# A change to a kernel

A Trainium2 kernel in raw Bass. Each change is traced through the code before it is run; then its result is given, and at the end why.

## The inputs

From the reference program:

~~~python
D_MODEL = 1024
BATCH = 1
SEQ = 512
DEPTH = 2
CTX_LEN = 256
GRID_W = 64
EPS = 1e-6
MLSTM_HEADS = 4
MLSTM_HEAD_DIM = D_MODEL // 8
MLSTM_WIDTH = MLSTM_HEADS * MLSTM_HEAD_DIM
MLSTM_CHUNK = 128
FORGET_BIAS = 4.0
SGU_GROUPS = 4
SGU_WIDTH = D_MODEL // 4
SGU_CHUNK = 128
CONV_WIDTH = D_MODEL // 4
CONV_K = 31
MIX_WIDTH = MLSTM_WIDTH + SGU_WIDTH + CONV_WIDTH
FFN_HIDDEN = int(math.ceil(8 * D_MODEL / 3 / 256)) * 256
Q_OFF = 0
K_OFF = MLSTM_WIDTH
V_OFF = 2 * MLSTM_WIDTH
O_OFF = 3 * MLSTM_WIDTH
GATE_OFF = 4 * MLSTM_WIDTH
SGU_OFF = GATE_OFF + 4 * MLSTM_HEADS
CONV_OFF = SGU_OFF + 2 * SGU_WIDTH
IN_COLS = CONV_OFF + 2 * CONV_WIDTH
HEAD_DIM = 64
PLE_DIM = 256
ROPE_THETA = 10000.0
BLOCK = 128
N_MIXERS = 3
LN_EPS = 1e-5
DEEPNORM_ALPHA = (2 * DEPTH) ** 0.25
DEEPNORM_BETA = (8 * DEPTH) ** -0.25
A_GROUPS = ((128, 1), (512, 4), (2048, 16))
A_HEADS = D_MODEL // HEAD_DIM
A_WIDTH = A_HEADS * HEAD_DIM
A_IN = 3 * len(A_GROUPS) * A_WIDTH + A_WIDTH
def setup_inputs(seed=0):
    out = dict(first_inputs(seed))
    for name, value in second_inputs(seed + 1).items():
        if name != "x":
            out[name + "_2"] = value
    return out
def setup_inputs(seed=0):
    import zlib
    import numpy as np
    out = dict(_drawn_inputs(seed))
    spreads = {}
    factors = {'norm1_g': 6.718,
     'mlstm_g': 21.536,
     'sgu_ln_g': 8.0,
     'sgu_ln_b': 8.0,
     'sgu_b': 8.0,
     'conv_b': 8.0,
     'conv_ln_g': 27.886,
     'conv_ln_b': 30.295,
     'norm2_g': 8.0,
     'final_g': 3.489,
     'b_sinks_2': 21.867}
    for name, (base, spread) in spreads.items():
        noise = np.random.default_rng([zlib.crc32(name.encode()), seed]).standard_normal(out[name].shape)
        drawn = base * np.exp(spread * noise) if base else spread * noise
        out[name] = jnp.asarray(drawn.astype(out[name].dtype))
    for name, factor in factors.items():
        out[name] = (out[name] * factor).astype(out[name].dtype)
    return out
~~~

## The kernel

This version passes the check below. Parts that the changes do not touch are left out, as marked.

~~~python
import numpy as np
import concourse.bass as bass
from concourse import mybir
from contextlib import ExitStack
FP32 = mybir.dt.float32
FP32R = mybir.dt.float32r
ALU = mybir.AluOpType
ACT = mybir.ActivationFunctionType
P = 128
D = 1024
KT = D // P
SEQ, CTX = 512, 256
# ... lines 13 to 39 left out
HP = AH // 2
A_TILES = 10
N_A = DEPTH * LAYER_TILES
N_AOUT = N_A + A_TILES * HP
N_PLE = (N_AOUT + KT, N_AOUT + 2 * KT + 3 + 2 * HP + KT)
N_B = N_PLE[0] + KT
N_BQZ = N_B + 3
# ... lines 47 to 53 stand in the diff
    if n < N_A:
        return not SV_P <= n % LAYER_TILES < U_P and not O_P <= n % LAYER_TILES < N_IN
    if n < N_AOUT:
        return (n - N_A) % A_TILES == 9
    if n < N_B:
        return True
    if n < N_BQZ:
        return False
    if n < N_BOUT:
        return n - N_BQZ in B_Z
# ... lines 64 to 102 left out
PIECES = ((2, 2, 2, 2, 2, 2, 2, 2, 2, 0, 0, 0), (1, 1, 1, 1, 1, 1, 2, 2, 2, 0, 0, 0))
def pieces_per_tile(l):
    return 3 if l == 0 else 2
def tiles_finished(l, t):
    done = lambda u: sum(PIECES[l][0:u]) // pieces_per_tile(l)
    return range(U_P + done(t), U_P + done(t + 1))
# ... lines 109 to 115 left out
def width(l, p=None):
    return T if l == 0 or (p is not None and K_P <= p < Q_P) else SEQ
def ranges(w):
    return [(0, SEQ), (SEQ, T)] if w == T else [(0, SEQ)]
def build_program(nc, xT, cT, cb_d, pc_d, fin_d, srow_d, consts_d, sguw_d, wg_d, wmod_d, win_d, wout_d, wgu_d, wdn_d,
                  b2_d, bmask_d, p_d, wa_d, wao_d, pleg_d, plep_d, wbk_d, wbqz_d, wbo_d, out_d):
    cursor = [nc.sbuf_base + (-nc.sbuf_base) % 64]
    addr_of = {}
    def place(name, shape, dt=FP32, addr=None):
        size = 4
        for s in shape[1:]:
            size *= s
        if addr is None:
            addr = cursor[0]
            cursor[0] += size + (-size) % 32
        assert addr + size <= nc.sbuf_usable_end, (name, addr + size, nc.sbuf_usable_end)
        addr_of[name] = addr
        return nc.alloc_sbuf_tensor_at(name, shape, dt, offset=addr)
    stack = ExitStack()
    with stack:
        def sem(name):
            return stack.enter_context(nc.semaphore(name))
        raw = [place(f"raw{i}", [P, KT * P]) for i in range(RING)]
        w_hi = [place(f"w_hi{i}", [P, KT, P], FP32R) for i in range(2)]
        w_lo = [place(f"w_lo{i}", [P, KT, P], FP32R, addr=addr_of[f"raw{i}"]) for i in range(RING)]
        Z = place("Z", [P, 4, T])
# ... lines 142 to 151 left out
        mskr = place("mskr", [P, 2, P], FP32R, addr=addr_of["mskd"])
# ... lines 153 to 191 left out
        srow = place("srow", [P, N_SROW], addr=addr_of["TH"])
        SVT = place("SVT", [P, NJ, 256], addr=addr_of["qfm"])
        GT = place("GT", [P, 2, T], addr=addr_of["qfm"] + NJ * 256 * 4)
        at = lambda name, i: addr_of[name] + 4 * D * i
        slot = lambda i: work + 4 * D * (i + 1)
        chk = place("chk", [P, 4, P], addr=addr_of["Ks"])
        cz = place("cz", [P, KT, 32], addr=addr_of["YC"] + 16 * D)
        cz2 = place("cz2", [P, KT, 32], addr=addr_of["wgh"])
        modt = {m: place(f"modt{m}", [P, KT, P], addr=a) for m, a in
                [(T_FIRST + 8 * j + i, at("X", i) if i < 6 else addr_of[("Ug", "ST0")[i - 6]]) for j in range(3) for i in range(8)]
                + [(i, at("XL", i) if i < 6 else slot(i - 6)) for i in range(T_FIRST)]
                + [(40 + i, at("kfm", i)) for i in range(6)] + [(46 + i, at("ktm", i)) for i in range(2)]}
        cb = place("cb", [P, 2, D], addr=addr_of["vtm"])
        cprod = place("cprod", [P, D], addr=addr_of["vtm"] + 8 * D)
        modv = {i: place(f"modv{i}", [P, D], addr=addr_of["vtm"] + (4 * i - 4) * D) for i in range(4, 8)}
        cbt = place("cbt", [P, 2, D], addr=addr_of["vtm"] + 20 * D)
        MT = place("MT", [P, T], addr=work)
        SQ = [[place(f"SQ{q}{i}", [P, T], addr=(addr_of["Z"] + i * T * 4, addr_of[f"modv{4 + i}"])[q]) for i in range(2)] for q in range(2)]
        SS = [place(f"SS{q}", [P, T], addr=(addr_of["Z"] + 2 * T * 4, addr_of["cprod"])[q]) for q in range(2)]
        MU = place("MU", [P, T], addr=addr_of["Z"] + 2 * T * 4)
        ri, rf, rb, rm = (place(f"row{i}", [8, T], addr=addr_of["tho"] + i * T * 4) for i in range(4))
        r2 = place("row4", [8, T], addr=addr_of["vtm"])
        RP = place("RP", [P, T], FP32R, addr=addr_of["tho"] + T * 4)
        NUM = [place(f"NUM{e}", [P, HEADS, P + 1], addr=addr_of["YC"] + e * 4 * (HEADS * (P + 1) + 4)) for e in range(2)]
        XF = place("XF", [P, KT, T], addr=addr_of["XH"])
        EP = [place(f"EP{i}", [P, HEADS, P], addr=addr_of["X"] + i * 4 * HEADS * P) for i in range(2 * NJ)]
        grow = place("grow", [16, T], addr=addr_of["Z"] + 3 * T * 4)
        HH = place("HH", [P, 8, T], FP32R, addr=work)
        HL = place("HL", [P, 8, T], FP32R, addr=work + 8 * T * 4)
        PS = stack.enter_context(nc.psum_tensor("PS", [P, 8, 512], FP32))
# ... lines 222 to 244 left out
        s_split = sem("weights_split")
        s_tile = sem("gemm_tile_done")
        s_evac = sem("gemm_tile_evacuated")
# ... lines 248 to 268 left out
        s_xl = sem("operand_split")
# ... lines 270 to 275 left out
        s_tre = sem("transposed_evacuated")
# ... lines 277 to 330 left out
        def split_weights(pool, s, dyn=0, k=KT):
# ... lines 332 to 335 left out
            for half in range(2):
# ... lines 337 to 341 left out
                pool.tensor_tensor(lo, src, hi.bitcast(FP32), ALU.subtract).then_inc(s_split, 1)
        def split_lower(pool, s, made, held=None):
# ... lines 344 to 346 left out
            if held is not None:
                pool.wait_ge(s_lnd, held)
            for half in range(2):
# ... lines 350 to 352 left out
                pool.tensor_tensor(w_lo[s % RING][:, ks, :], src, w_hi[s % 2][:, ks, :].bitcast(FP32), ALU.subtract).then_inc(s_split, 1)
        def gemm_step(pe, s, i, rh, rl, w, k):
            hi, lo = w_hi[s % 2][:, i, :], w_lo[s % RING][:, i, :]
            for a, b in ranges(w):
                pe.matmul(acc(s)[:, a:b], hi, rh[:, i, a:b], start=i == 0, stop=False)
                pe.matmul(acc(s)[:, a:b], hi, rl[:, i, a:b], start=False, stop=False)
            for a, b in ranges(w):
                last = pe.matmul(acc(s)[:, a:b], lo, rh[:, i, a:b], start=False, stop=i == k - 1)
            if i == k - 1:
                last.then_inc(s_tile, 1)
        def gemm_tile(pe, s, rh, rl, w, dyn=0, k=KT, ready=None):
            pe.wait_ge(s_split, 2 * s + 1 + 2 * dyn)
            if s >= 2:
                pe.wait_ge(s_evac, s - 1 + dyn)
            for i in range(k):
                if i == k // 2:
                    pe.wait_ge(s_split, 2 * s + 2 + 2 * dyn)
                if ready:
                    ready(i)
                gemm_step(pe, s, i, rh, rl, w, k)
# ... lines 373 to 376 left out
        def first_tiles(pe, s, rh, rl, w, sem, done, k0=0, k1=KT, between=None):
            if k0 == 0:
                pe.wait_ge(s_split, 2 * s + 4)
                if s >= 2:
                    pe.wait_ge(s_evac, s)
            last = KT - 3
            for i in range(k0, min(k1, last)):
                if between:
                    between(i)
                pe.wait_ge(sem, done + i + 1)
                for e in range(2):
                    gemm_step(pe, s + e, i, rh, rl, w, KT)
            if k1 == KT:
                for e in range(2):
                    for i in range(last, KT):
                        pe.wait_ge(sem, done + i + 1)
                        gemm_step(pe, s + e, i, rh, rl, w, KT)
        b2_at = addr_of["tri"]
# ... lines 395 to 400 left out
        bmask = place("bmask", [P, 7 * P], addr=addr_of["B2"])
        KB = place("KB", [P, 2, SEQ], addr=addr_of["B2"] + 7 * P * 4)
        YH2 = place("YH2", [P, KT, SEQ], FP32R)
        YL2 = place("YL2", [P, KT, SEQ], FP32R)
# ... lines 405 to 407 left out
        PB = [place(f"PB{i}", [P, 7, P], addr=addr_of["PT"] + i * 7 * P * 4) for i in range(2)]
        PWL = place("PWL", [P, 2 * KT, P], FP32R, addr=addr_of["PT"])
        PWR = place("PWR", [P, 2 * KT, P], addr=addr_of["PT"])
        PWH = place("PWH", [P, 2 * KT, P], FP32R, addr=addr_of["PT"] + 2 * KT * P * 4)
        ZS = place("ZS", [P, SEQ])
        QS = place("QS", [P, 2, SEQ])
        PL = place("PL", [P, 2, SEQ], FP32R)
        PH = place("PH", [P, 2, SEQ], FP32R, addr=addr_of["QS"])
        smax = place("smax", [P, 2, 4])
        ssum = place("ssum", [P, 2, 4])
        esink = place("esink", [P, 2, 4])
        X2 = place("X2", [P, KT, SEQ], addr=addr_of["XH"])
# ... lines 420 to 430 stand in the diff
        s_ex = sem("attention_exp_made")
        s_pn = sem("attention_probabilities_made")
        s_pt = sem("attention_probabilities_transposed")
        s_pth = sem("attention_probabilities_copied")
        s_pv = sem("attention_values_done")
# ... lines 436 to 448 left out
        K_ROPE = 3 * HP
        V_EVENT = 20 + 3 * HP
        def a_at(e, t):
            return N_A + A_TILES * e + t
# ... lines 453 to 463 left out
        def second_sp(sp, load, tile_of):
            with sp.Fori(0, HP // 2) as i:
                for t in range(2 * A_TILES):
                    load(N_A + t, tile_of(wa_d, 2 * A_TILES * i + t), 2 * A_TILES * i)
            def out_and_ple(l, s, w):
                for u in range(KT):
# ... lines 470 to 473 left out
                    load(s + u, w[u])
                with sp.Fori(0, 2) as i:
                    for u in range(4):
                        load(N_PLE[l] + u, tile_of(pleg_d[l], 4 * i + u), 4 * i)
            out_and_ple(0, N_AOUT, wao_d)
# ... lines 479 to 487 stand in the diff
                sp.dma_start(out_d[:, u], X2[:, u]).then_inc(s_out, 16)
            sp.wait_ge(s_out, 16 * KT)
        def second_pool(pool):
            def out_and_ple(l, s):
                for u in range(2 * KT):
# ... lines 493 to 500 left out
            with pool.Fori(0, HP // 2) as i:
                for t in range(2 * A_TILES):
                    split_weights(pool, N_A + t, 2 * A_TILES * i)
            out_and_ple(0, N_AOUT)
            for t in range(3):
                split_weights(pool, N_B + t)
            for kv in range(2):
                with pool.Fori(0, HP // 4) as i:
                    for u in range(4):
                        split_weights(pool, N_BQZ + 8 * kv + u, 4 * i)
            out_and_ple(1, N_BOUT)
        def second_pe(pe):
            def transpose_v(event, src, strided):
                pe.wait_ge(s_tre, event)
                for j in range(NX):
                    part = src[:, j:SEQ:4] if strided else src[:, j * P:(j + 1) * P]
# ... lines 517 to 524 stand in the diff
                    pe.wait_ge(s_evac, n + 1)
                    transpose_v(20 + 3 * e + g, Z[:, n % 4, 0:SEQ], g > 0)
            def a_scores(e, r):
                qk = QK[e % 2]
                if r == 0:
                    pe.wait_ge(s_rope, 3 * e + 3)
                if NX * e + r:
                    pe.wait_ge(s_sm, 2 * (NX * e + r))
                for b in range(NX):
                    k0 = P * max(b - 1, 0)
                    for h in range(2):
                        hs = slice(64 * h, 64 * h + 64)
                        pe.matmul(PS[32 * b:32 * b + 32, 4 + h, 0:2 * P], qk[hs, 0, P * b + r:P * (b + 1):4], qk[hs, 1, k0:k0 + 2 * P],
# ... lines 538 to 554 left out
            def a_values(e):
                pe.wait_ge(s_pth, a_head(e, NX - 1, 1) + 1)
                pe.wait_ge(s_tre, 20 + 3 * e + 3)
# ... lines 558 to 564 left out
                                      start=r == 0 and g == 1, stop=False, skip_group_check=True)
                out = PS[:, 6, :].rearrange("p (r q) -> p r q", r=4)
                parts = [(0, 0, 0)] + [(b, m, b - 1 + m) for b in range(1, NX) for m in range(2)]
                for b, m, blk in parts:
                    for h in range(2):
                        hs = slice(64 * h, 64 * h + 64)
# ... lines 571 to 576 stand in the diff
                pe.wait_ge(s_rope, K_ROPE + 1 + e + 1)
                pe.wait_ge(s_sm, b_head(e, 0))
                if e:
                    pe.wait_ge(s_ao, HP + e - 1)
                kv = e // (HP // 2)
                for b in range(NX):
                    for h in range(2):
                        hs = slice(64 * h, 64 * h + 64)
                        last = pe.matmul(b_scores(h, b), QB[hs, e % 2, b * P:(b + 1) * P], KB[hs, kv, max(b - 1, 0) * P:(b + 1) * P],
# ... lines 586 to 595 left out
            def b_values(e):
# ... lines 597 to 599 left out
                if e == 0:
                    pe.wait_ge(s_tre, V_EVENT + 1)
# ... lines 602 to 608 left out
                last.then_inc(s_pv, 1)
            def out_steps(s, u, done, k0, k1):
                hi, lo = (XH2, XL2) if s == N_BOUT else (YH2, YL2)
                if k0 == 0:
                    pe.wait_ge(s_split, 2 * (s + u) + 2)
                    pe.wait_ge(s_evac, s + u - 1)
# ... lines 615 to 623 stand in the diff
            def p_tile(l, u):
                if u == 0:
                    pe.wait_ge(s_pl, l + 1)
                pe.wait_ge(s_pwl, KT * l + u + 1)
                if u == 5:
                    pe.wait_ge(s_rstd, roots_before(5) + l + 1)
                if u >= 6:
                    pe.wait_ge(s_used, used(N_PLE[l] + u - 6))
                for i in range(2):
# ... lines 633 to 635 left out
                    pe.matmul(out, hi, PL[:, i, :], start=False, stop=False)
# ... lines 637 to 646 left out
            def ple(l):
                p_tile(l, 3)
                p_tile(l, 4)
                first_tiles(pe, N_PLE[l], XH2, XL2, SEQ, s_xl, KT * (5 + 2 * l))
                for u in range(2, KT):
                    if u in (2, 4, 5):
                        p_tile(l, (5, None, 6, 7)[u - 2])
                    gemm_tile(pe, N_PLE[l] + u, XH2, XL2, SEQ)
            first_tiles(pe, N_A, XH2, XL2, SEQ, s_xl, KT * 4)
            for t in range(2, 8):
                a_tile(0, t)
            a_values_transposed(0, 0)
# ... lines 659 to 696 stand in the diff
                    b_all_scores(e + 1)
# ... lines 698 to 721 stand in the diff
            def z_tile(n):
                tile(n)
                act.activation(TH[:, 0:SEQ], acc(n)[:, 0:SEQ], ACT.Tanh, scale=0.5).then_inc(s_evac, 1)
            def a_tile(e, t):
                if e >= HP:
                    return
                if t < 3:
                    if e:
                        act.wait_ge(s_tr, 20 + 3 * (e - 1) + t + 1)
                    elif t == 0:
                        act.wait_ge(s_tre, 20)
                        act.wait_ge(s_used, used(N_A - 1))
                elif t == 3:
                    act.wait_ge(s_used, used(a_at(e, 0) - 1))
                else:
                    act.wait_ge(s_rope, 3 * e + t // 2 - 1)
                if t == 9:
                    z_tile(a_at(e, t))
                else:
                    tile(a_at(e, t)).then_inc(s_evac, 1)
            def a_swap(e, g):
                if e < HP:
                    n = a_at(e, 2 * g)
                    swap(2, Z[:, n % 4:n % 4 + 2, 0:SEQ], n + 2, 3 * e + g)
            def a_value_copy(e, g):
                if e < HP:
# ... lines 748 to 750 left out
                    act.activation(VT[:, g].rearrange("p j d -> p (j d)"), PS[:, 7, :], ACT.Copy).then_inc(s_tre, 1)
# ... lines 752 to 758 left out
                    act.wait_ge(s_pt, a_head(e, r, h) + 1)
                    if e and r == 0:
                        act.wait_ge(s_pv, e)
                    act.activation(PT[:, h, r].rearrange("p m q -> p (m q)"), PS[:, 1 + 2 * h, :], ACT.Copy).then_inc(s_pth, 1)
            def upper(e, first):
                act.wait_ge(s_ao, first + e + 1)
# ... lines 765 to 788 stand in the diff
                    act.wait_ge(s_sm, b_head(e, h) + 1)
                    m = smax[:, h]
                    for b in range(NX):
                        s = SM[h][:, b_span(b)]
                        act.activation(s, s, ACT.Exp, bias=m[:, b:b + 1], accum_out=ssum[:, h, b:b + 1])
# ... lines 794 to 811 left out
            def eight(s, l):
                act.wait_ge(s_used, used(s - 1))
                for u in range(KT):
# ... lines 815 to 821 left out
                    act.activation(Z[:, n % 4, 0:SEQ], acc(n)[:, 0:SEQ], ACT.Identity).then_inc(s_evac, 1)
# ... lines 823 to 825 left out
            def split_x(k):
                act.wait_ge(s_xn, KT * 4 + k + 1)
                act.activation(XH2[:, k], X2[:, k], ACT.Copy).then_inc(s_xh, 1)
            def split_b(k):
                act.wait_ge(s_used, used(N_PLE[0] + k))
                act.activation(YH2[:, k], X2[:, k], ACT.Copy).then_inc(s_xh, 1)
            def layer_norm(l):
# ... lines 833 to 842 left out
                def biased(k):
                    act.wait_ge(s_xl, KT * (5 + 2 * l) + k + 1)
                    act.activation(X2[:, k], X2[:, k], ACT.Identity, bias=lnp[:, l, 1, k:k + 1]).then_inc(s_xb, 1)
                for k in range(KT):
                    act.wait_ge(s_xn, KT * (5 + l) + k + 1)
                    act.activation(XH2[:, k], X2[:, k], ACT.Identity, bias=lnp[:, l, 1, k:k + 1]).then_inc(s_xh, 1)
# ... lines 849 to 851 left out
            def ple(l):
                for u in range(KT):
# ... lines 854 to 858 left out
                    act.activation(Z[:, n % 4, 0:SEQ], acc(n)[:, 0:SEQ], ACT.Tanh, scale=0.5).then_inc(s_evac, 1)
# ... lines 860 to 869 left out
            act.wait_ge(s_xl, KT * 5)
            masks = b2_d[:, 0:4 * 768].rearrange("p (r s) -> p r s", r=4)
            for b in range(NX):
                rows, k0 = slice(32 * b, 32 * b + 32), P * max(b - 1, 0)
                act.dma_start(amask[rows, :, 0:2 * P], masks[rows, :, k0:k0 + 2 * P]).then_inc(s_b2, 16)
            act.dma_start(amask[:, :, 2 * P:4 * P], masks[:, :, SEQ:768]).then_inc(s_b2, 16)
            act.dma_start(B2[:, 4 * SEQ:], b2_d[:, 4 * 768:]).then_inc(s_b2, 16)
            for t in range(8):
                a_tile(0, t)
# ... lines 879 to 881 left out
            a_tile(0, 8)
            a_value_copy(0, 1)
            a_tile(0, 9)
            for e in range(HP):
                a_exp(e, 0)
                a_tile(e + 1, 0)
                a_value_copy(e, 2)
                a_copies(e, 0)
                for r in range(1, NX):
                    a_exp(e, r)
# ... lines 892 to 925 stand in the diff
        def second_dve(dve, link, linked_loop):
            def lower(q, k):
# ... lines 928 to 936 stand in the diff
                cut = lambda v: v if split is None else v.rearrange("p k (q r) -> p k r q", r=split)
                dve.tensor_tensor(out, cut(x), cut(xs), ALU.add).then_inc(s_rope, 1)
            def a_rope(e, g):
                if e < HP:
                    if e >= 2:
                        dve.wait_ge(s_sc, NX * (e - 1))
                    slot = a_at(e, 2 * g) % 4
                    out = QK[e % 2][:, 2 * g:2 * g + 2]
                    if g:
                        rope(Z[:, slot:slot + 2, 0:SEQ], 2, 64 * (3 * e + g + 1), out.rearrange("p k (r q) -> p k r q", r=4), 4)
                    else:
                        rope(Z[:, slot:slot + 2, 0:SEQ], 2, 64 * (3 * e + g + 1), out)
# ... lines 949 to 963 left out
            def gated_lower(e, first):
                dve.wait_ge(s_yh, 16 + first + e + 1)
                hi, lo = (XH2, XL2) if first else (YH2, YL2)
                dve.tensor_tensor(lo[:, e], ZS[:], hi[:, e].bitcast(FP32), ALU.subtract).then_inc(s_y, 1)
            def z_gate(n, done):
                dve.wait_ge(s_evac, n + 1)
                dve.wait_ge(s_y, 16 + done)
                dve.scalar_tensor_tensor(out=ZS[:], in0=TH[:, 0:SEQ], scalar=1.0, in1=Z[:, n % 4, 0:SEQ],
                                         op0=ALU.add, op1=ALU.mult).then_inc(s_used, 1)
                dve.wait_ge(s_used, used(n))
            def b_rope(e):
# ... lines 975 to 981 stand in the diff
                    dve.wait_ge(s_sc, A_STEPS + e + 1)
                    dve.wait_ge(s_pt, c - 1)
                    dve.tensor_tensor(word[:, 1 + h:2 + h], ones[:, 0:1], ones[:, 0:1], ALU.mult)
                    m = smax[:, h]
                    for b in range(NX):
# ... lines 987 to 999 left out
            def eight(s, l):
                dve.memset(TH[:, 0:SEQ], 0.0).then_inc(s_lacc, 1)
                for u in range(KT):
                    if u == 4:
                        dve.wait_ge(s_ph, l + 1)
                        dve.tensor_tensor(PL[:], Praw[:], PH[:].bitcast(FP32), ALU.subtract).then_inc(s_pl, 1)
                    dve.wait_ge(s_evac, s + u + 1)
# ... lines 1007 to 1012 left out
            def layer_norm(l):
# ... lines 1014 to 1020 left out
                def biased_lower(k):
                    dve.wait_ge(s_xh, KT * (5 + 2 * l) + k + 1)
                    dve.scalar_tensor_tensor(out=XL2[:, k], in0=X2[:, k], scalar=lnp[:, l, 1, k:k + 1], in1=XH2[:, k].bitcast(FP32),
                                             op0=ALU.add, op1=ALU.subtract).then_inc(s_xl, 1)
# ... lines 1025 to 1029 left out
            def ple(l):
                dve.wait_ge(s_xb, KT * (l + 1))
                for u in range(KT):
                    n = N_PLE[l] + u
                    g = Z[:, n % 4, 0:SEQ]
                    dve.wait_ge(s_evac, n + 1)
# ... lines 1036 to 1045 left out
                upper(k)
                lower(4, k - 1)
            lower(4, KT - 1)
            dve.wait_ge(s_b2, 96)
            for g in range(3):
                a_rope(0, g)
# ... lines 1052 to 1062 stand in the diff
                                         op0=ALU.mult, op1=ALU.mult).then_inc(s_ao, 1)
                gated_lower(e, 0)
            eight(N_AOUT, 0)
            layer_norm(0)
            ple(0)
# ... lines 1068 to 1091 stand in the diff
        block = stack.enter_context(nc.Block())
        @block.sync
        def _(sp):
            sp.dma_start(cact[:], cT).then_inc(s_c, 16)
            sp.dma_start(ident[:], consts_d[:, 0:P]).then_inc(s_id, 16)
            for k in range(KT):
# ... lines 1098 to 1102 left out
            def load(s, src, dyn=0, cols=KT * P):
                if s >= RING:
                    sp.wait_ge(s_tile, s - RING + 1 + dyn)
                sp.dma_start(raw[s % RING][:, 0:cols], src).then_inc(s_raw[s % RING], 16)
            def tile_of(w, i):
                return w[bass.ds(i, 1)].rearrange("a p n -> (a p) n")
            for l in range(DEPTH):
                n0 = l * LAYER_TILES
                if l:
                    for p in range(RING):
                        load(n0 + p, win_d[l, IN_ORDER[p]])
                    sp.wait_ge(s_tile, n0)
                    sp.wait_ge(s_used, used(n0 - 1))
                else:
                    for m in range(KT, 2 * KT):
                        mod_chunk(m, s_modw[m])
                    load(n0, win_d[l, IN_ORDER[0]])
                    for m in range(KT):
                        mod_chunk(m, s_modw[m])
                    load(n0 + 1, win_d[l, IN_ORDER[1]])
# ... lines 1123 to 1130 left out
                for p in range(RING if l else 2, N_IN):
                    if l == 0 and p == 3:
                        sp.wait_ge(s_mod, 1)
                    if l == 0 and p in CHUNKS_AT:
                        b = CHUNKS_AT.index(p)
# ... lines 1136 to 1138 left out
                    load(n0 + p, win_d[l, IN_ORDER[p]])
                for u in range(KT):
                    load(n0 + N_IN + u, wout_d[l, u])
# ... lines 1142 to 1146 left out
                for p, (h0, hn) in enumerate(PARTS):
                    s = part_start(l, p)
                    with sp.Fori(0, 2 * hn // 4) as i:
                        for u in range(4):
                            load(s + u, tile_of(wgu_d[l], 4 * i + 2 * h0 + u), 4 * i)
                    with sp.Fori(0, 2) as i:
                        for u in range(4):
                            load(s + 2 * hn + u, tile_of(wdn_d[l, :, :, h0 * P:(h0 + hn) * P], 4 * i + u), 4 * i, hn * P)
            second_sp(sp, load, tile_of)
# ... lines 1156 to 1184 left out
        def _(pe):
# ... lines 1186 to 1211 left out
            def chunk_columns(evacuated, bank, col, half):
                pe.wait_ge(s_mge, evacuated)
# ... lines 1214 to 1217 left out
            def transpose_tile(l, e, src, nj):
                pe.wait_ge(s_tre, 10 * l + e)
# ... lines 1220 to 1222 left out
            def k_transposed(l, h):
                pe.wait_ge(s_evac, l * LAYER_TILES + K_P + h + 1)
                transpose_tile(l, (0, 1, 3, 5)[h], kfm[:, h], NJ)
            def v_transposed(l, h):
                pe.wait_ge(s_evac, l * LAYER_TILES + V_P + h + 1)
# ... lines 1228 to 1263 left out
            def gate_rows(l):
                pe.wait_ge(s_btm, l + 1)
                pe.wait_ge(s_evac, l * LAYER_TILES + 2)
# ... lines 1267 to 1314 left out
            def tile_part(l, p, part, k0, k1):
# ... lines 1316 to 1318 left out
                if k0 == 0:
                    if part == 0:
                        pe.wait_ge(s_split, 2 * n + 1)
                        pe.wait_ge(s_evac, n - 1)
                    else:
                        pe.wait_ge(s_evac, n)
                for i in range(k0, k1):
                    if part == 0 and i == KT // 2:
                        pe.wait_ge(s_split, 2 * n + 2)
                    last = three(out, w_hi[n % 2][:, i, :], w_lo[n % RING][:, i, :], i, a, b, i == 0)
                if k1 == KT and part == (width(l, p) == T):
# ... lines 1330 to 1337 left out
            def first_pair(l):
                n = l * LAYER_TILES
                pe.wait_ge(s_split, 2 * n + 4)
                if n:
                    pe.wait_ge(s_evac, n)
                for i in range(KT):
                    pe.wait_ge(s_xl, 2 * KT * l + i + 1)
# ... lines 1345 to 1351 left out
            def in_projection(l):
# ... lines 1353 to 1429 left out
                pe.wait_ge(s_tre, 10 * (l + 1))
# ... lines 1431 to 1448 left out
            def scores(l, t):
                d, j = mlstm_steps(l)[t][0:2]
                js = slice(j * P, (j + 1) * P)
                if outputs_before(l, t) == outputs_before(l, 0):
                    pe.wait_ge(s_e, outputs_before(l + 1, 0))
                    pe.wait_ge(s_evac, l * LAYER_TILES + U_P)
# ... lines 1455 to 1512 left out
            def mlstm(l):
# ... lines 1514 to 1528 left out
                def out_steps(k0, k1):
                    first_tiles(pe, l * LAYER_TILES + N_IN, XH, XL, width(l), s_y, KT * l, k0, k1)
                out_steps(0, 2)
                for i in range(2):
                    h_transposed(l, i)
                out_steps(2, 3)
                for i in range(2, len(gate_order(l))):
                    h_transposed(l, i)
                out_steps(3, KT)
            pe.wait_ge(s_one, 3)
            pe.wait_ge(s_id, 16)
            for l in range(DEPTH):
# ... lines 1541 to 1556 left out
                for u in range(2, KT):
                    gemm_tile(pe, n0 + N_IN + u, XH, XL, width(l))
                norm(2 * l + 1, width(l))
                for p, (h0, hn) in enumerate(PARTS):
                    s = part_start(l, p)
                    if p == 0:
                        first_tiles(pe, s, XH, XL, width(l), s_xl, KT * (2 * l + 1))
                    if p == 0:
                        for u in (2, 3):
                            gemm_tile(pe, s + u, XH, XL, width(l))
                    with pe.Fori(p == 0, 2 * hn // 4) as i:
                        for u in range(4):
                            gemm_tile(pe, s + u, XH, XL, width(l), 4 * i)
                    def hidden_ready(k):
                        pe.wait_ge(s_used, used(s + 2 * k + 1))
                    with pe.Fori(0, 2) as i:
                        for u in range(4):
                            gemm_tile(pe, s + 2 * hn + u, HH, HL, width(l), 4 * i, hn, hidden_ready if u == 0 else None)
# ... lines 1575 to 1577 left out
        def _(act):
# ... lines 1579 to 1588 left out
            def norm(q, l, w):
# ... lines 1590 to 1606 left out
                act.wait_ge(s_xl, KT * (q + 1))
            def load_mod(l, slot, m):
                act.dma_start(modv[4 + slot][:], m).then_inc(s_mvw[4 + slot], 16)
# ... lines 1610 to 1617 left out
            def evacuate(s, out, func=ACT.Identity, bias=0.0, scale=1.0, w=T, dyn=0, need=None, signal=True):
                act.wait_ge(s_tile, s + 1 + dyn)
                if need is not None:
                    act.wait_ge(s_used, need)
                ins = act.activation(out, acc(s)[:, 0:w], func, bias=bias, scale=scale)
                return ins.then_inc(s_evac, 1) if signal else ins
            def residual_tiles(s0, l, gate, dyn, w, u, q=None):
                s = s0 + u
                if u == KT - 1:
                    roots()
                    act.wait_ge(s_acc, sums_before(q) + KT - 2)
                    for n, (a, b) in enumerate(ranges(w)):
                        if n < len(ranges(w)) - 1:
                            act.wait_ge(s_res, q)
                        else:
                            act.wait_ge(s_evac, s + 1)
# ... lines 1634 to 1640 left out
                last.then_inc(s_evac, 1)
                if q is not None:
# ... lines 1643 to 1659 left out
            for l in range(DEPTH):
# ... lines 1661 to 1665 left out
                def in_tile(p, out, func=ACT.Identity, scale=1.0):
# ... lines 1667 to 1672 left out
                    last.then_inc(s_evac, 1)
# ... lines 1674 to 1685 left out
                def transposed_copy(e, out, nj=NJ):
                    act.wait_ge(s_tr, 10 * l + e + 1)
                    act.activation(out, banks(6, 8)[:, 0:nj * P].rearrange("p (j c) -> p j c", c=P), ACT.Copy).then_inc(s_tre, 1)
# ... lines 1689 to 1698 left out
                def weights(i):
# ... lines 1700 to 1707 left out
                    out = weights_of(l, mlstm_steps(l).index(steps[i]))
# ... lines 1709 to 1782 left out
                def weighted_keys(t):
                    d, j = steps[t][0:2]
                    c = updates_before(l, t)
                    if t == 0:
                        act.wait_ge(s_tre, 10 * (l + 1))
# ... lines 1788 to 1889 left out
                for p, (h0, hn) in enumerate(PARTS):
                    s = part_start(l, p)
                    def hidden(i, m):
                        for e in range(2):
# ... lines 1894 to 1900 left out
                            act.activation(TH[:, 0:w], acc(n)[:, 0:w], ACT.Tanh, scale=0.5).then_inc(s_evac, 1)
# ... lines 1902 to 1905 left out
                        if m is not None:
# ... lines 1907 to 1930 left out
        def _(dve):
# ... lines 1932 to 1949 left out
            def norm(q, l, w):
# ... lines 1951 to 1954 left out
                def scaled(k):
                    if k >= 4:
                        dve.wait_ge(s_xl, KT * q + k - 3)
# ... lines 1958 to 1963 left out
                def lower(k):
# ... lines 1965 to 1968 left out
                    last.then_inc(s_xl, 1)
# ... lines 1970 to 1991 left out
            def mod_read(a, b, bank, done, col=0):
                dve.wait_ge(s_modd, done)
# ... lines 1994 to 2030 left out
            def add_residual(s0, u, dyn, w, q=None):
                s = s0 + u
                dve.wait_ge(s_evac, s + 1 + dyn)
# ... lines 2034 to 2036 left out
                if q is not None:
# ... lines 2038 to 2040 left out
            def add_last_residual(s, l, gate, w, q):
                u = KT - 1
                dve.wait_ge(s_tile, s + 1)
                for n, (a, b) in enumerate(ranges(w)):
                    last = dve.scalar_tensor_tensor(out=X[:, u, a:b], in0=acc(s)[:, a:b], scalar=mods[l][:, gate + u, n:n + 1], in1=X[:, u, a:b],
                                                    op0=ALU.mult, op1=ALU.add)
                    last.then_inc(s_res if n < len(ranges(w)) - 1 else s_evac, 1)
# ... lines 2048 to 2061 left out
            for l in range(DEPTH):
# ... lines 2063 to 2091 left out
                def gated_linear(f):
                    dve.wait_ge(s_evac, n0 + 2 * f + 2)
# ... lines 2094 to 2097 left out
                def gelu_argument(i):
                    p = SV_P + i if i < 2 else U_P + i - 2
                    dve.wait_ge(s_evac, n0 + p + 1)
# ... lines 2101 to 2145 left out
                for r, xs, xc in ((ri, PS[0:8, 3, :], PS[0:8, 4, 0:CTX]), (rf, PS[0:8, 5, :], PS[0:8, 4, CTX:2 * CTX]),
                                  (rb, PS[0:8, 6, :], PS[0:8, 7, 0:CTX])):
                    dve.tensor_copy(r[:, ss], xs)
# ... lines 2149 to 2184 left out
                dve.wait_ge(s_tre, 10 * l + 5)
# ... lines 2186 to 2329 left out
                dve.wait_ge(s_evac, n0 + N_IN)
# ... lines 2331 to 2354 left out
                for p, (h0, hn) in enumerate(PARTS):
                    s = part_start(l, p)
                    def hidden(i, link_in):
                        if more:
                            mod_tiles(l + 1, mod_first(p), 4 * i, 4, mod_first(p) // 4 + 1, link_in)
                        for e in range(2):
# ... lines 2361 to 2363 left out
                            dve.wait_ge(s_evac, n + 2 + 4 * i)
# ... lines 2365 to 2372 left out
                    if q is not None:
                        link(dve.memset(SS[1][:, 0:w], 0.0))
                    if q is None:
# ... lines 2376 to 2394 left out
def kernel(**inputs):
# ... lines 2396 to 2459 left out
    rope = np.stack([np.tile(cos, (4, 1)), np.concatenate([-sin, sin, -sin, sin])], axis=1)
# ... lines 2461 to 2474 left out
    arrays["b2"] = np.concatenate([am.reshape(P, -1), rope.reshape(P, -1), lnp, sink], axis=1)
# ... lines 2476 to 2486 left out
~~~

## The check

Each version is built for the chip and then run in the instruction-level simulator with its race detector on. The run must end, and the outputs must be finite and agree with the reference within bounds. A version can fail by a data race, a semaphore race, a deadlock, NaN or inf, wrong values, a read of memory that it has not written, or a refusal by the build. The simulator fills memory that was never written with NaN and refuses most reads of bytes that still belong to an earlier tile.

## Change 1, to the kernel above

~~~diff
--- before.py
+++ after.py
@@ -47,7 +47,7 @@
 N_BOUT = N_BQZ + 2 * HP
 N_ALL = N_PLE[1] + KT
 V_BANK = (1, 3, 4, 5, 7, 6, 1, 3)
-B_Q, B_Z = (0, 1, 3, 5, 7, 9, 11, 13), (2, 4, 6, 8, 10, 12, 14, 15)
+B_Q, B_V, B_Z = (-1, 1, 2, 4, 6, 8, 10, 12), 0, (3, 5, 7, 9, 11, 13, 14, 15)
 def part_start(l, p):
     return l * LAYER_TILES + N_IN + KT + sum(2 * PARTS[q][1] + KT for q in range(p))
 def staged(n):
@@ -420,11 +420,13 @@
         XH2 = place("XH2", [P, KT, SEQ], FP32R, addr=addr_of["XH"] + KT * SEQ * 4)
         XL2 = place("XL2", [P, KT, SEQ], FP32R, addr=addr_of["XH"] + 2 * KT * SEQ * 4)
         QK = [place(f"QK{i}", [P, 6, SEQ], addr=addr_of["X"] + i * 6 * SEQ * 4) for i in range(2)]
+        QP = place("QP", [P, 1, SEQ], addr=addr_of["PL"])
         QB = place("QB", [P, 2, SEQ], addr=addr_of["X"] + 4 * SEQ * 4)
         Praw = place("Praw", [P, 2, SEQ], addr=addr_of["X"])
         s_b2 = sem("second_block_constants_loaded")
         s_bm = sem("mixer_b_mask_loaded")
         s_swp = sem("rope_halves_swapped")
+        s_swq = sem("first_query_halves_swapped")
         s_rope = sem("rope_applied")
         s_sc = sem("attention_scores_done")
         s_sm = sem("attention_scores_masked")
@@ -479,9 +481,9 @@
             sp.wait_ge(s_sm, 2 * A_STEPS)
             sp.dma_start(bmask[:], bmask_d).then_inc(s_bm, 16)
             for t in range(3):
-                load(N_B + t, wbk_d[t])
+                load(N_B + t, wbk_d[t] if t < 2 else wbqz_d[0])
             for u in range(2 * HP):
-                load(N_BQZ + u, wbqz_d[2 * B_Q.index(u) if u in B_Q else 2 * B_Z.index(u) + 1])
+                load(N_BQZ + u, wbk_d[2] if u == B_V else wbqz_d[2 * B_Q.index(u) if u in B_Q else 2 * B_Z.index(u) + 1])
             out_and_ple(1, N_BOUT, wbo_d)
             for u in range(KT):
                 sp.wait_ge(s_used, used(N_PLE[1] + u))
@@ -517,8 +519,15 @@
                     last = pe.transpose(PS[:, 7, j * P:(j + 1) * P], part, ident[:])
                 last.then_inc(s_tr, 1)
             def a_tile(e, t):
-                if e < HP:
+                if e < HP and (e, t) != (HP - 1, A_TILES - 1):
                     gemm_tile(pe, a_at(e, t), XH2, XL2, SEQ)
+            def last_gate_steps(k0, k1):
+                n = a_at(HP - 1, A_TILES - 1)
+                if k0 == 0:
+                    pe.wait_ge(s_split, 2 * n + 2)
+                    pe.wait_ge(s_evac, n - 1)
+                for k in range(k0, k1):
+                    gemm_step(pe, n, k, XH2, XL2, SEQ, KT)
             def a_values_transposed(e, g):
                 if e < HP:
                     n = a_at(e, 6 + g)
@@ -571,6 +580,15 @@
                         last = pe.matmul(out[hs, :, 32 * b:32 * b + 32], VT[:, 0, blk, hs], PT[:, h, :, m, 32 * b:32 * b + 32],
                                          start=False, stop=(b, m) == (NX - 1, 1), skip_group_check=True)
                 last.then_inc(s_pv, 1)
+            def b_keys(u, k0, k1):
+                n = N_B + u
+                if k0 == 0:
+                    pe.wait_ge(s_evac, n - 1)
+                for k in range(k0, k1):
+                    if k % 4 == 0:
+                        pe.wait_ge(s_split, 2 * n + 1 + k // 4)
+                    pe.wait_ge(s_xl, KT * 6 + k + 1)
+                    gemm_step(pe, n, k, YH2, YL2, SEQ, KT)
             def b_tile(u):
                 gemm_tile(pe, N_BQZ + u, YH2, YL2, SEQ)
             def b_all_scores(e):
@@ -615,9 +633,7 @@
                 for k in range(k0, k1):
                     pe.wait_ge(s_y, done + k + 1)
                     gemm_step(pe, s + u, k, hi, lo, SEQ, KT)
-            def out_tiles(s, done):
-                for u in range(2):
-                    out_steps(s, u, done, KT - 1, KT)
+            def out_tiles(s):
                 hi, lo = (XH2, XL2) if s == N_BOUT else (YH2, YL2)
                 for u in range(2, KT):
                     gemm_tile(pe, s + u, hi, lo, SEQ)
@@ -659,38 +675,48 @@
             a_tile(0, 8)
             a_values_transposed(0, 1)
             a_tile(0, 9)
-            a_fill = ((0, 0, 4), (0, 4, 7), (1, 0, 4), (1, 4, 7))
             for e in range(HP):
                 a_scores(e, 0)
                 a_tile(e + 1, 0)
                 a_values_transposed(e, 2)
                 if e == HP - 1:
-                    out_steps(N_AOUT, a_fill[0][0], KT * 2, *a_fill[0][1:])
+                    last_gate_steps(0, 4)
                 a_transposes(e, 0)
                 for r in range(1, NX):
                     a_scores(e, r)
                     a_tile(e + 1, 2 * r - 1)
                     a_tile(e + 1, 2 * r)
-                    if e == HP - 1:
-                        out_steps(N_AOUT, a_fill[r][0], KT * 2, *a_fill[r][1:])
+                    if e == HP - 1 and r == 1:
+                        last_gate_steps(4, KT)
+                    elif e == HP - 1:
+                        out_steps(N_AOUT, 0, KT * 2, 4 * r - 8, 4 * r - 4 - r // 3)
                     a_transposes(e, r)
                 a_tile(e + 1, 7)
+                if e == HP - 1:
+                    out_steps(N_AOUT, 1, KT * 2, 0, 2)
                 a_values(e)
                 a_values_transposed(e + 1, 0)
                 a_tile(e + 1, 8)
                 a_values_transposed(e + 1, 1)
                 a_tile(e + 1, 9)
-            out_tiles(N_AOUT, KT * 2)
+            out_steps(N_AOUT, 1, KT * 2, 2, 6)
+            out_steps(N_AOUT, 0, KT * 2, 7, KT)
+            out_steps(N_AOUT, 1, KT * 2, 6, KT)
+            out_tiles(N_AOUT)
             layer_norm(0)
             ple(0)
-            first_tiles(pe, N_B, YH2, YL2, SEQ, s_xl, KT * 6)
-            gemm_tile(pe, N_B + 2, YH2, YL2, SEQ)
-            pe.wait_ge(s_evac, N_B + 3)
-            transpose_v(V_EVENT, Z[:, (N_B + 2) % 4, 0:SEQ], False)
+            b_keys(0, 0, 7)
+            b_keys(1, 0, 4)
+            b_keys(0, 7, KT)
+            b_keys(1, 4, KT)
             b_tile(B_Q[0])
+            b_tile(B_V)
+            pe.wait_ge(s_evac, N_BQZ + B_V + 1)
+            transpose_v(V_EVENT, Z[:, (N_BQZ + B_V) % 4, 0:SEQ], False)
             b_tile(B_Q[1])
+            pe.wait_ge(s_tre, V_EVENT + 1)
             b_all_scores(0)
-            b_tile(B_Z[0])
+            b_tile(B_Q[2])
             for e in range(HP):
                 b_transposes(e, 0)
                 if e + 1 < HP:
@@ -698,24 +724,31 @@
                 else:
                     out_steps(N_BOUT, 0, KT * 3, 0, 6)
                 b_transposes(e, 1)
-                if e + 2 < HP:
-                    b_tile(B_Q[e + 2])
-                if e == HP - 1:
+                if e < 6:
+                    b_tile(B_Z[e])
+                elif e == 6:
+                    b_tile(B_Z[7])
+                else:
                     out_steps(N_BOUT, 0, KT * 3, 6, 7)
-                    out_steps(N_BOUT, 1, KT * 3, 0, 7)
+                    out_steps(N_BOUT, 1, KT * 3, 0, 2)
                 b_values(e)
-                if e + 1 < HP:
-                    b_tile(B_Z[e + 1])
-            out_tiles(N_BOUT, KT * 3)
+                if e + 3 < HP:
+                    b_tile(B_Q[e + 3])
+                elif e == 5:
+                    b_tile(B_Z[6])
+            out_steps(N_BOUT, 1, KT * 3, 2, 6)
+            out_steps(N_BOUT, 0, KT * 3, 7, KT)
+            out_steps(N_BOUT, 1, KT * 3, 6, KT)
+            out_tiles(N_BOUT)
             layer_norm(1)
             ple(1)
         def second_act(act, link, roots, rstd, evacuate):
-            def swap(k, src, evacuated, ropes):
+            def swap(k, src, evacuated, ropes, out=QS, done=s_swp):
                 act.wait_ge(s_evac, evacuated)
                 if ropes:
                     act.wait_ge(s_rope, ropes)
                 for q in range(4):
-                    act.dma_start(QS[32 * (q ^ 1):32 * (q ^ 1) + 32, 0:k], src[32 * q:32 * q + 32]).then_inc(s_swp, 16)
+                    act.dma_start(out[32 * (q ^ 1):32 * (q ^ 1) + 32, 0:k], src[32 * q:32 * q + 32]).then_inc(done, 16)
             def tile(n):
                 act.wait_ge(s_tile, n + 1)
                 return act.activation(Z[:, n % 4, 0:SEQ], acc(n)[:, 0:SEQ], ACT.Identity)
@@ -765,24 +798,25 @@
                 act.activation((XH2 if first else YH2)[:, e], ZS[:], ACT.Copy).then_inc(s_yh, 1)
             def b_query(e):
                 n = N_BQZ + B_Q[e]
-                if e < 2:
+                if e in (1, 2):
                     act.wait_ge(s_rope, K_ROPE + 1)
-                elif e == 2:
+                elif e == 3:
                     act.wait_ge(s_tr, V_EVENT + 1)
-                else:
+                elif e:
                     act.wait_ge(s_rope, K_ROPE + e)
                 tile(n).then_inc(s_evac, 1)
-                swap(1, Z[:, n % 4:n % 4 + 1, 0:SEQ], n + 1, K_ROPE + 1 + e)
+                if e:
+                    swap(1, Z[:, n % 4:n % 4 + 1, 0:SEQ], n + 1, K_ROPE + 1 + e)
+                else:
+                    swap(1, Z[:, n % 4:n % 4 + 1, 0:SEQ], n + 1, 0, QP, s_swq)
             def b_gate(e):
                 n = N_BQZ + B_Z[e]
                 if e:
                     act.wait_ge(s_used, used(N_BQZ + B_Z[e - 1]))
-                if e == 0:
-                    act.wait_ge(s_rope, K_ROPE + 1)
-                elif e == 1:
-                    act.wait_ge(s_rope, K_ROPE + 2)
-                elif e == HP - 1:
-                    act.wait_ge(s_rope, K_ROPE + 1 + HP - 1)
+                if e < 2:
+                    act.wait_ge(s_rope, K_ROPE + 2 + e)
+                elif e == 6:
+                    act.wait_ge(s_rope, K_ROPE + 2 + 6)
                 z_tile(n)
             def b_exp(e):
                 for h in range(2):
@@ -892,34 +926,43 @@
                     a_tile(e + 1, 2 * r - 1)
                     a_swap(e + 1, r - 1)
                     a_tile(e + 1, 2 * r)
+                    if e == HP - 1 and r == 1:
+                        a_tile(e, 9)
                     a_copies(e, r)
                 a_tile(e + 1, 7)
                 upper(e, 0)
                 a_value_copy(e + 1, 0)
                 a_tile(e + 1, 8)
                 a_value_copy(e + 1, 1)
-                a_tile(e + 1, 9)
+                if e + 1 < HP - 1:
+                    a_tile(e + 1, 9)
             eight(N_AOUT, 0)
             layer_norm(0)
             ple(0)
             act.wait_ge(s_xl, KT * 7)
             act.wait_ge(s_bm, 16)
-            for t in range(3):
+            for t in range(2):
                 tile(N_B + t).then_inc(s_evac, 1)
-                if t == 1:
-                    swap(2, Z[:, N_B % 4:N_B % 4 + 2, 0:SEQ], N_B + 2, 0)
+            swap(2, Z[:, N_B % 4:N_B % 4 + 2, 0:SEQ], N_B + 2, 0)
             b_query(0)
+            tile(N_BQZ + B_V).then_inc(s_evac, 1)
             b_query(1)
             b_exp(0)
+            b_query(2)
             for e in range(HP):
                 b_copies(e, 0)
-                b_gate(e)
                 b_copies(e, 1)
                 if e + 1 < HP:
                     b_exp(e + 1)
-                if e + 2 < HP:
-                    b_query(e + 2)
+                if e < 6:
+                    b_gate(e)
+                elif e == 6:
+                    b_gate(7)
                 upper(e, HP)
+                if e + 3 < HP:
+                    b_query(e + 3)
+                elif e == 5:
+                    b_gate(6)
             eight(N_BOUT, 1)
             layer_norm(1)
             ple(1)
@@ -928,9 +971,12 @@
                 hi, lo = (YH2, YL2) if q == 6 else (XH2, XL2)
                 dve.wait_ge(s_xh, KT * q + k + 1)
                 dve.tensor_tensor(lo[:, k], X2[:, k], hi[:, k].bitcast(FP32), ALU.subtract).then_inc(s_xl, 1)
-            def rope(x, k, swaps, out, split=None):
-                dve.wait_ge(s_swp, swaps)
-                xs = QS[:, 0:k]
+            def rope(x, k, swaps, out, split=None, swapped=QS):
+                if swapped is QS:
+                    dve.wait_ge(s_swp, swaps)
+                else:
+                    dve.wait_ge(s_swq, swaps)
+                xs = swapped[:, 0:k]
                 cos, sin = (ropet[:, i:i + 1].to_broadcast([P, k, SEQ]) for i in range(2))
                 dve.tensor_tensor(x, x, cos, ALU.mult)
                 link(dve.tensor_tensor(xs, xs, sin, ALU.mult))
@@ -975,7 +1021,7 @@
                 if e >= 2:
                     dve.wait_ge(s_sc, A_STEPS + e - 1)
                 slot = (N_BQZ + B_Q[e]) % 4
-                rope(Z[:, slot:slot + 1, 0:SEQ], 1, 64 * (K_ROPE + 1 + e + 1), QB[:, e % 2:e % 2 + 1])
+                rope(Z[:, slot:slot + 1, 0:SEQ], 1, 64 * (K_ROPE + 1 + e) if e else 64, QB[:, e % 2:e % 2 + 1], swapped=QS if e else QP)
             def b_mask(e):
                 for h in range(2):
                     c = b_head(e, h)
@@ -1052,11 +1098,14 @@
             for e in range(HP):
                 a_mask(e, 0)
                 a_normalise(e, 0)
-                z_gate(a_at(e, 9), e)
+                if e < HP - 1:
+                    z_gate(a_at(e, 9), e)
                 for r in range(1, NX):
                     a_mask(e, r)
                     a_normalise(e, r)
                     a_rope(e + 1, r - 1)
+                    if e == HP - 1 and r == 2:
+                        z_gate(a_at(e, 9), e)
                 dve.wait_ge(s_pv, e + 1)
                 z = ZS[:].rearrange("p (q r) -> p q r", r=4)
                 dve.scalar_tensor_tensor(out=z, in0=PS[:, 6, :].rearrange("p (r q) -> p q r", r=4), scalar=0.5, in1=z,
@@ -1068,24 +1117,24 @@
             lower(6, KT - 1)
             dve.wait_ge(s_bm, 16)
             rope(Z[:, N_B % 4:N_B % 4 + 2, 0:SEQ], 2, 64 * (K_ROPE + 1), KB[:])
+            b_rope(0)
             dve.wait_ge(s_tr, V_EVENT + 1)
             dve.tensor_copy(VT[:, 0].rearrange("p j d -> p (j d)"), PS[:, 7, :]).then_inc(s_tre, 1)
-            b_rope(0)
             b_mask(0)
             b_rope(1)
             b_normalise(0)
             for e in range(HP):
                 if e + 1 < HP:
                     b_mask(e + 1)
-                z_gate(N_BQZ + B_Z[e], HP + e)
+                if e + 2 < HP:
+                    b_rope(e + 2)
                 if e + 1 < HP:
                     b_normalise(e + 1)
+                z_gate(N_BQZ + B_Z[e], HP + e)
                 dve.wait_ge(s_pv, HP + e + 1)
                 dve.scalar_tensor_tensor(out=ZS[:], in0=PS[:, 4, :], scalar=0.5, in1=ZS[:],
                                          op0=ALU.mult, op1=ALU.mult).then_inc(s_ao, 1)
                 gated_lower(e, HP)
-                if e + 2 < HP:
-                    b_rope(e + 2)
             eight(N_BOUT, 1)
             layer_norm(1)
             ple(1)
~~~

### Trace

1. Hunks in order.
 - B_Q, B_V, B_Z: tile order of mixer B.
 - QP is placed on PL's address; new semaphore s_swq.
 - sp loads: tile N_B+2 becomes query 0, tile N_BQZ+0 becomes V.
 - PE: last_gate_steps, b_keys, out_tiles without the k=7 steps, new A and B loops (s_tile, s_evac, s_split, s_y).
 - ACT: swap takes out/done, b_query and b_gate waits, A gate 7 moved, B loop reordered.
 - DVE: rope takes swapped, b_rope counts, z_gate of A moved into r==2, B loop reordered, b_rope(0) before the V copy.

2. Constants. AH is 16, so HP=8; N_B=N_AOUT+16, N_BQZ=N_B+3, N_BOUT=N_BQZ+16. B_Q[0]=-1 gives tile N_B+2, for which the printed staged lines return False; B_V=0 is not in B_Z, so it is unstaged. Counting from N_B: k0 0, k1 1, Q0 2, V 3, Q1 4, Q2 5, Z0 6, Q3 7, Z1 8, Q4 9, Z2 10, Q5 11, Z3 12, Q6 13, Z4 14, Q7 15, Z5 16, Z6 17, Z7 18. Every u in 0..15 is in exactly one of B_Q, B_V, B_Z, and the load line finds a source for each: u=0 takes `wbk_d[2]`, and `wbqz_d[0]` goes to N_B+2.

3. PE and ACT order of B tiles. PE: k0, k1, Q0, V, Q1, Q2, then e=0: Z0, Q3; e=3: Z3, Q6; e=4: Z4, Q7; e=5: Z5, Z6; e=6: Z7. This is tile order. ACT: k0, k1, b_query(0), V, b_query(1), b_query(2), then the same list, with b_gate(6) after upper(5) and b_gate(7) in e=6. So s_tile and s_evac counts name the right tiles.

4. Does a tile overwrite its Z slot (n%4) early?
 - Q1 and Q2 fall on k0 and k1: `if e in (1, 2)` waits K_ROPE+1, the KB rope.
 - Z0 falls on Q0: waits K_ROPE+2, which is Q0's rope.
 - Q3 falls on V: waits s_tr V_EVENT+1.
 - Z1 falls on Q1: K_ROPE+3.
 - Q4 on Q2, Q5 on Q3, Q6 on Q4, Q7 on Q5: K_ROPE+e is exactly rope e-2.
 - Z6 (17) falls on Q6 (13): K_ROPE+8, rope 6.
 - Z2, Z3, Z4, Z5, Z7 fall on gates two or three earlier, covered by `used(N_BQZ + B_Z[e - 1])`.
 Each rope had waited for its swap DMAs, so their reads are finished too. All slots hold.

5. QP on PL: who still reads PL? PE's p_tile(0,u) reads it during ple(0). b_query(0) first does tile(N_B+2), waiting s_tile N_B+3; the Trainium skill's tensor-engine page states that matmuls complete in program order, so those reads are over. The four DMAs write all 128 partitions of QP and raise s_swq to 64, which b_rope(0) awaits before reading. The next write of PL is on DVE in eight(N_BOUT,1); before it, b_rope(1) on DVE waits for Q1's swap, which ACT starts only after s_rope K_ROPE+2, the rope of b_rope(0). QP is 2 KiB inside PL's 4 KiB and adds no space.

6. Semaphore sharing. KB's swap raises s_swp while Q0's swap is in flight; the DMA page warns that two DMAs sharing a semaphore can satisfy a wait early. Here Q0 has s_swq. Q1's swap waits K_ROPE+2, after both ropes, and is the 26th on s_swp; b_rope(1) waits 64*(24+2). Q7 is the 32nd and b_rope(7) waits 64*32. Counts agree.

7. Bank 7 and V. b_rope(0) now precedes the V copy, so the scores' rope wait no longer implies that bank 7 has been read. PE has `pe.wait_ge(s_tre, V_EVENT + 1)` before b_all_scores(0), and V_EVENT=44 is followed by the DVE increment to 45. Closed.

8. b_keys. Tile N_B waits s_evac N_B-1, tile N_B+1 waits N_B; each covers its own accumulator. Split waits come at k=0 (2n+1) and k=4 (2n+2). With segments 0..7, 0..4, 7, 4..8 each k runs once, start at k=0, s_tile for N_B before N_B+1. s_xl waits KT*6+k+1 per k.

9. A's last gate, n=N_AOUT-1. PE skips it in e=6 and runs k 0..4 then 4..8 in e=7. ACT evacuates after a_exp(7,1); slot n%4 last held a_at(7,5), and the s_rope wait is 21+3=24, the rope of that pair. TH was last read by z_gate(6), before s_ao, which upper(6) awaited. DVE runs z_gate(7) after normalise(7,2): it needs s_evac N_AOUT, which ACT gives without needing r=2, and s_y 16+7 from gated_lower(6). Of DVE's work, PE's transposes(7,2) need only normalise before that gate. No cycle. PS bank 6 is scaled with ZS after z_gate, in DVE order.

10. A's output tiles. Tile 0: r=2 gives 0..4, r=3 gives 4..7 (4*3-4-1=7), then 7. Tile 1: 0..2, 2..6, 6..8. Each k once, and s_tile is raised for tile 0 first. Tile 1 at k0=0 waits s_evac N_AOUT, the gate, already reachable; s_y 16+7 covers k=6. The weight copies of tile 1 need the gate's matmuls done, at r=1. The Pool lines of out_and_ple are left out; their printed counterparts need nothing later than before.

11. B loop deadlock question. DVE trip e: mask(e+1), b_rope(e+2), normalise(e+1), z_gate(e). b_rope(e+2) needs query e+2: for e=0 ACT issues it before the loop; for e=3 it is query 5, issued at the end of ACT trip 2 after upper(2), which DVE trip 2 enables. Its QB slot needs s_sc A_STEPS+e+1, scores(e), done. For e < 6, ACT b_gate(e) follows b_exp(e+1), which needs mask(e+1) only; z_gate(e) comes after normalise(e+1), which needs that exp. Trip 6: b_gate(7) waits used(Z6), z_gate(6), whose evacuation was in trip 5. PE's Z7 needs only Z5 evacuated. No cycle.

12. PE's ends in B. Z0 needs Q1 evacuated, Z1 needs Z0, Z6 needs Q7: all earlier on ACT. Trip 7: tile 0 k 0..6 needs s_y 24+6, k=6 needs 24+7 from gated_lower(6); tile 1 needs s_evac N_BOUT, Z7. The remaining steps 2..6, 7, 6..8 complete both in order. ZS is rewritten by z_gate only after s_y 16+done, so upper has read it.

13. Weighing. No fault was found; the riskiest new access is the swap DMA into QP over PL, closed by the s_tile wait in tile(N_B+2) and the s_swq wait. The unprinted bodies of b_transposes, b_copies and b_values remain a residual doubt. The forecast is a pass.

Verdict before the run: it passes the check (chance of passing: 88 in 100).

### Result

The version passed the check. It also gave the right result on a Trainium2 chip.

## Why change 1 passed

A near version failed with a data race:

~~~text
PsumBankConflict: PSUM bank conflict (core 0): PE WRITE(PS) and the earlier DVE READ(PS) both use PSUM bank 7, partitions 0-31, and nothing orders them: the earlier instruction is DVE instruction #1703 and engine PE is only synchronized with DVE instructions through #1702.
Prior Instruction I-22737 : DVE TensorCopy wait:S[transposed]>=45 out=[dt.float32@VT_209_set:[[1536, 128], [1, 512]]] in=[dt.float32@PS_set+3584:[[4096, 128], [1, 512]]]  update:S[transposed_evacuated]++1
[cut]
~~~

From that version to this one:

~~~diff
--- before.py
+++ after.py
@@ -715,4 +715,5 @@
             transpose_v(V_EVENT, Z[:, (N_BQZ + B_V) % 4, 0:SEQ], False)
             b_tile(B_Q[1])
+            pe.wait_ge(s_tre, V_EVENT + 1)
             b_all_scores(0)
             b_tile(B_Q[2])
~~~

The easiest break is PSUM bank 7, which holds the transposed V. Formerly DVE copied bank 7 into `VT` and then ran `b_rope(0)`. PE's rope wait before its first scores, `pe.wait_ge(s_rope, K_ROPE + 1 + e + 1)`, therefore also covered the copy.

The change moves `b_rope(0)` ahead of that copy, so the rope count is reached while bank 7 may still be unread. The line `pe.wait_ge(s_tre, V_EVENT + 1)` before `b_all_scores(0)` replaces the lost cover. `V_EVENT` is 20 + 24 = 44, and the copy's increment takes `s_tre` to 45.

The near version lacks that one line. Its message names the DVE TensorCopy I-22737, reading bank 7 into `VT` and incrementing `transposed_evacuated`, as instruction #1703, with PE synchronized only through #1702. That fits a PE held by the rope just before the copy. The PE writer is cut from the message; it is likely a score matmul, since the missing wait stood directly before those.

The deciding rule, that two engines' accesses to one bank and quadrant need an order, is in the message and on the Trainium skill's PSUM page, which reports a collision error and wrong data on trn2. The near version on a chip: not run.

The trace in hindsight. The forecast was right. Step 7 decided it: it saw that the rope wait "no longer implies that bank 7 has been read" and closed it with the `s_tre` wait at 45, exactly what the near version lacks. Step 13 ranked the `QP` swap as the riskiest access, while the near run shows bank 7. Step 10 rested on left-out Pool lines and step 13 on left-out bodies of `b_transposes`, `b_copies` and `b_values`; the pass settles those doubts for the simulator, and the chip gave the right result.

To carry over. When work on one engine is reordered, check each wait elsewhere that covered a later-moved PSUM read only because that read came before the counted instruction, and look for a wait on the read's own semaphore.
